# A change to a kernel

A Trainium2 kernel in raw Bass. Each change is traced through the code before it is run; then its result is given, and at the end why.

## The inputs

From the reference program:

~~~python
D_MODEL = 1024
BATCH = 1
SEQ = 128
DEPTH = 2
DEC_BATCH = 1
DEC_SEQ = 512
PAST_LEN = 128
GRID_W = 64
N_MOD = 9
D_FF = 2816
H_MLA = 8
QK_NOPE = 64
ROPE_DIM = 32
V_HD = 64
Q_LORA = 256
KV_LORA = 128
D_MLA = H_MLA * V_HD
MLA_SCALE = (QK_NOPE + ROPE_DIM) ** -0.5
H_RWKV = 4
RWKV_HD = 64
D_RWKV = H_RWKV * RWKV_HD
LORA_WA = 64
LORA_G = 128
RWKV_COLS = 3 * D_RWKV + 4 * LORA_WA + LORA_G
DECAY_SCALE = 0.6065306597126334
RWKV_GN_EPS = 64e-5
H_RET = 4
RET_DK = 64
RET_DV = 64
D_RET = H_RET * RET_DV
RET_CHUNK = 128
RET_COLS = 2 * H_RET * RET_DK + 3 * D_RET
RET_GN_EPS = 1e-5
D_MIX = D_MLA + D_RWKV + D_RET
IN_COLS = Q_LORA + KV_LORA + ROPE_DIM + RWKV_COLS + RET_COLS
ROPE_BASE = 10000.0
Q_BLOCK = 128
NORM_EPS = 1e-6
kernel_name = 'hybrid_mla_rwkv7_retention_prefix_dit_step'
_drawn_inputs = setup_inputs
def setup_inputs(seed: int = 0) -> dict:
    key = jax.random.key(seed)
    keys = jax.random.split(key, 40)
    counter = [0]
    def nk():
        kk = keys[counter[0]]
        counter[0] += 1
        return kk
    def nrm(shape, s=1.0):
        return s * jax.random.normal(nk(), shape, jnp.float32)
    def gain(shape):
        return 1.0 + nrm(shape, 0.05)
    rwkv_off = jnp.array([0.0, 0.0, 0.0, 0.0, 0.85, 1.0, 0.0, 1.0], jnp.float32)[None, :, None]
    rwkv_sc = jnp.array([0.5, 0.5, 0.5, 0.5, 0.05, 0.05, 0.1, 0.05], jnp.float32)[None, :, None]
    return {
        'x_prompt': nrm((BATCH, SEQ, D_MODEL)),
        'x_sample': nrm((DEC_BATCH, DEC_SEQ, D_MODEL)),
        'cache_mla_ckv': nrm((DEC_BATCH, DEPTH, PAST_LEN, KV_LORA)),
        'cache_mla_krope': nrm((DEC_BATCH, DEPTH, PAST_LEN, ROPE_DIM)),
        'state_rwkv': nrm((DEC_BATCH, DEPTH, 2, H_RWKV, RWKV_HD, RWKV_HD), 0.5),
        'state_ret': nrm((DEC_BATCH, DEPTH, 2, H_RET, RET_DK, RET_DV), 0.5),
        'c': nrm((DEC_BATCH, D_MODEL)),
        'c_ctx': nrm((D_MODEL,)),
        'norm_g': gain((DEPTH, 6, D_MODEL)),
        'w_mod': nrm((DEPTH, D_MODEL, N_MOD * D_MODEL), D_MODEL ** -0.5),
        'b_mod': nrm((DEPTH, N_MOD * D_MODEL), 0.02),
        'ffn_wi': nrm((DEPTH, 2, D_MODEL, 2 * D_FF), D_MODEL ** -0.5),
        'ffn_wo': nrm((DEPTH, 2, D_FF, D_MODEL), D_FF ** -0.5),
        'w_in': nrm((DEPTH, D_MODEL, IN_COLS), D_MODEL ** -0.5),
        'w_out': nrm((DEPTH, D_MIX, D_MODEL), D_MIX ** -0.5),
        'mla_norm_q': gain((DEPTH, Q_LORA)),
        'mla_norm_kv': gain((DEPTH, KV_LORA)),
        'mla_wq_up': nrm((DEPTH, Q_LORA, H_MLA * (QK_NOPE + ROPE_DIM)), Q_LORA ** -0.5),
        'mla_wkv_up': nrm((DEPTH, KV_LORA, H_MLA * (QK_NOPE + V_HD)), KV_LORA ** -0.5),
        'rwkv_mu': jax.random.uniform(nk(), (DEPTH, RWKV_COLS), jnp.float32),
        'rwkv_vec': rwkv_off + rwkv_sc * nrm((DEPTH, 8, D_RWKV)),
        'rwkv_lora_up': nrm((DEPTH, 4, LORA_WA, D_RWKV), 0.5 * LORA_WA ** -0.5),
        'rwkv_g_up': nrm((DEPTH, LORA_G, D_RWKV), LORA_G ** -0.5),
        'ret_gn': gain((DEPTH, 2, D_RET)),
    }
def setup_inputs(seed=0):
    import zlib
    import numpy as np
    out = dict(_drawn_inputs(seed))
    spreads = {}
    factors = {'cache_mla_ckv': 2.959, 'cache_mla_krope': 5.228, 'state_rwkv': 12.058, 'mla_norm_q': 8.0}
    for name, (base, spread) in spreads.items():
        noise = np.random.default_rng([zlib.crc32(name.encode()), seed]).standard_normal(out[name].shape)
        drawn = base * np.exp(spread * noise) if base else spread * noise
        out[name] = __import__('jax').numpy.asarray(drawn.astype(out[name].dtype))
    for name, factor in factors.items():
        out[name] = (out[name] * factor).astype(out[name].dtype)
    return out
~~~

## The kernel

This version passes the check below. Parts that the changes do not touch are left out, as marked.

~~~python
from contextlib import ExitStack
import numpy as np
import concourse.bass as bass
from concourse import mybir
F32 = mybir.dt.float32
F32R = mybir.dt.float32r
ALU = mybir.AluOpType
ACT = mybir.ActivationFunctionType
AX = mybir.AxisListType.X
P = 128
D = 1024
KD = D // P
DEPTH = 2
LAT, CTX, PAST = 512, 128, 128
TOK = LAT + CTX
NT = TOK // P
NL = LAT // P
D_FF = 2816
NF = D_FF // P
H_MLA, NOPE, ROPE, VHD = 8, 64, 32, 64
# ... lines 21 to 30 left out
SUBS = ("ffn", "mix", "ffn")
# ... lines 32 to 52 left out
LOW_SLOT = {"ffn": (10, 11, 13), "mix": (7, 8, 8)}
CUT_SLOT = {"ffn": (12, 14), "mix": (6, 7)}
GATE_SLOT = {"ffn": (5, 6, 7, 8), "mix": (4, 4, 5, 5)}
# ... lines 56 to 68 stand in the diff
def wa_bank(c, d):
    return 6 + d if c == 0 else (5 + 2 * d) ^ flip(c - 1)
def side_bank(c, b):
# ... lines 72 to 83 left out
        self.at, self.end = start, start + size
# ... lines 85 to 89 left out
def build(nc, i, o):
    ctx = ExitStack()
    with ctx:
        base = (nc.sbuf_base + 127) // 128 * 128
        whole = Fixed(base, nc.sbuf_usable_end - base)
        def place(name, shape, at, dt=F32):
# ... lines 96 to 133 left out
        part_hi = [place(f"part_hi{s}", [P, HK, P], r_hi + at, F32R) for s, at in enumerate(part_at)]
        part_lo = [place(f"part_lo{s}", [P, HK, P], r_lo + at, F32R) for s, at in enumerate(part_at)]
# ... lines 136 to 141 left out
        sum3_lo = [place(f"sum3_lo{k}", [P, 2, HT], at, F32R)
                   for k, at in enumerate((at_gates + s_words, r_wor + 4 * s_words))]
        sums = [place(f"sums{b}", [P, HK, HT], r_act + 4 * 5 * D + b * s_words) for b in range(2)]
        f_p1, f_p5, f_u2, f_s2 = (place(name, [P, HT], at_sg + 4 * HT * n)
                                  for n, name in enumerate(("f_p1", "f_p5", "f_u2", "f_s2")))
# ... lines 147 to 167 left out
        PS = ctx.enter_context(nc.psum_tensor("PS", [P, 8, 512], F32))
# ... lines 169 to 309 left out
        sml = keep("sml", [P, 40])
# ... lines 311 to 332 left out
        Pm = keep("Pm", [P, 2, TOK], rb)
# ... lines 334 to 338 left out
        mx = keep("mx", [P, 40], rb)
        nb = keep("nb", [P, 40], rb)
        rsum = keep("rsum", [P, 40], rb)
# ... lines 342 to 390 left out
        kk = keep("kk", [P, 2, RWW], rb)
# ... lines 392 to 403 left out
        X = [keep(f"X{d}", [P, NH, P], rq) for d in range(2)]
# ... lines 405 to 432 left out
        GN = ((yc, sqg, gst), (yc2, sqg2, gst2))
        S = {}
        def stage(name, per):
            S[name] = Stage(ctx.enter_context(nc.semaphore(name)), per)
        def series(name, per, *names):
            s_ = ctx.enter_context(nc.semaphore(name))
            for turn, one in enumerate(names):
                S[one] = Stage(s_, per, turn, len(names))
        stage("mix_columns", 16)
        stage("mla_tables", 16 * 6)
        stage("mla_weights", 16)
        stage("ret_tables", 16 * 10)
        stage("lora_tables", 16 * 6)
        stage("rwkv_tables", 16 * 2)
        stage("finish_tables", 16 * 2)
        stage("rwkv_states", 16 * 2)
        stage("mix_stored", 16 * 4)
        for name, per in (("rs_q", 3), ("kr", 3), ("kr_all", 1), ("kr_rest", 3), ("q_mm", 8), ("q_top", 8),
                          ("q_rope", 24), ("k_mm", 4), ("k_even", 4), ("k_odd", 4), ("v_mm", 6),
                          ("v_out", 6), ("s_mm", 40), ("p_exp", 40), ("pv", 40)):
            stage(name, per)
        series("probs_turned", 40, "p_T5", "p_T")
        series("probs_turned_out", 40, "pt5", "pt")
        series("squares_gained", 1, "sq_qkv", "q_gained")
        series("mean_squares", 1, "ms_q", "ms_kv")
        series("kv_latent", 1, "rc_kv", "ckv")
        series("kv_sums", 1, "ss_qkv", "rt_kv")
        series("cached_kv", 1, "co_T", "co")
        series("row_maxima", 40, "s_max", "s_bias")
        series("attended", 5, "r_inv", "o_out")
        for name, per in (("rot_mm", 4), ("rot_sin", 4), ("rot_cos", 4), ("roped", 4), ("kt_T", 5), ("kt_out", 5),
                          ("v_decayed", 5), ("kv_mm", 5), ("kv_out", 5), ("ret_chain", 12), ("rs_mm", 5), ("rs_masked", 5),
                          ("q_decayed", 4), ("ro_mm", 5), ("ret_in", 2)):
            stage(name, per)
        for name, per in (("gn_sq", 10), ("gn_scaled", 10), ("g_silu", 1), ("g_gain", 5)):
            stage(name, per)
        series("gated", 5, "g_mul", "ret_o")
        series("gn_statistics", 10, "gn_sum", "gn_mean", "gn_centred")
        stage("gn_ss", 10)
        series("gn_rstd", 10, "gn_ms", "gn_rs")
        for name, per in (("mix_constants", 5), ("nbr_sum", 9), ("own_part", 9), ("shifted", 9), ("kk_inv", 4), ("lora_act", 2)):
            stage(name, per)
        series("chunk_tensor", 5, "wa_mm", "cs_mm", "tok_T")
        series("chunk_scalar", 5, "w_tanh", "a_tanh", "decays", "p_inv", "alpha_tok", "kappa_tok")
        series("chunk_vector", 5, "w_bias", "w_sig", "a_sig", "pc", "alpha", "rho", "b_a", "beta", "rk", "beta_tok", "v_tok",
               "bv")
        series("chunk_gpsimd", 5, "kd_a", "kd", "kd_sum", "kappa")
        series("solve_products", 5, "lb_mm0", "lb_mm1", "lk_mm0", "lk_mm1", "lv_mm0", "lv_mm1")
        series("masked_products", 5, "lm40", "lm41")
        series("chunk_rows_out", 5, "lb0", "lb1", "lko0", "lko1")
# ... lines 483 to 489 stand in the diff
        stage("t10", 30)
        stage("t11", 30)
        series("solve_results", 5, "gh_mm0", "gh_mm1", "fin_mm0", "fin_mm1", "yl_mm0", "yl_mm1")
        series("gh_out", 5, "gh0", "gh1")
        series("yl", 5, "yl_out0", "yl_out1")
        series("n", 5, "n_out0", "n_out1")
        series("mt_rg", 4, "mt_out0", "rg_out0", "mt_out1", "rg_out1")
        for d in range(2):
            for name, per in (("x", 50), ("xt", 10), ("dx_mm", 25)):
                stage(name + str(d), per)
        for name, per in (("gate_mm", 5), ("gate_out", 5), ("cols_T", 6), ("cols_out", 6)):
            stage(name, per)
        series("states", 3, "st_mm", "st_out")
        series("latent_y", 4, "y_mm", "y_sum")
        series("all_columns", 2, "all_T", "all_out")
        series("rwkv_finish", 5, "y_dirs", "y_gain", "y_bonus", "rwkv_o")
        def until(eng, l, name, k):
            if S[name].per * l + k > 0:
                eng.wait_ge(S[name].sem, S[name].value(l, k))
        def PP(bank, at, n):
            return PSF[:, bank * 512 + at:bank * 512 + at + n]
        def mix_tables(sp, l):
# ... lines 512 to 514 left out
            for dst, src in ((cosm[:], i["cosm"]), (sinm[:], i["sinm"]), (wk[:], i["wk"][l]), (wv[:], i["wv"][l]),
                             (ckvT[:, 0:PAST], i["ckvc"][l]), (krT[0:ROPE, 0:PAST], i["krc"][l])):
                sp.dma_start(dst, src).then_inc(S["mla_tables"].sem, 16)
        def mix_sync(sp, l):
# ... lines 519 to 522 left out
            for dst, src in ((permT[:], i["permT"]), (dmask[:], i["dmask"]), (xi[:], i["xi"]), (zeta[:], i["zeta"]),
                             (gch[:], i["gch"]), (rgn[:], i["rgn"][l]),
                             (Rall[:, 0, 0, :, :], i["st_ret"][l][:, 0]), (Rall[:, NL - 1, 1, :, :], i["st_ret"][l][:, 1])):
                sp.dma_start(dst, src).then_inc(S["ret_tables"].sem, 16)
            until(sp, l, "q_rope", 24)
            until(sp, l, "co", 1)
            for dst, src in ((cosr[:], i["cosr"]), (sinr[:], i["sinr"])):
                sp.dma_start(dst, src).then_inc(S["ret_tables"].sem, 16)
# ... lines 531 to 536 left out
            for dst, src in ((v01[:], i["v01"][l]), (upw[:], i["upw"][l]), (upa[:], i["upa"][l]), (hsel[:], i["hsel"]),
                             (tri[:], i["tri"]), (lvl[:], i["lvl"])):
                sp.dma_start(dst, src).then_inc(S["lora_tables"].sem, 16)
            until(sp, l, "ret_o", 5)
            for dst, src in ((id64[:], i["id64"]), (mask2[:], i["mask2"])):
                sp.dma_start(dst, src).then_inc(S["rwkv_tables"].sem, 16)
            until(sp, l, "o_out", 5)
            until(sp, l, "mix_stored", 48)
            for dst, src in ((STa[:, 0, 0, :, :], i["st_rwkv"][l][:, 0]),
                             (STa[:, NL - 1, 1, :, :], i["st_rwkv"][l][:, 1])):
                sp.dma_start(dst, src).then_inc(S["rwkv_states"].sem, 16)
            until(sp, l, "wa_mm", 5)
            until(sp, l, "w_bias", 5)
            for dst, src in ((gup[:], i["gup"][l]), (v7[:], i["v7"][l])):
                sp.dma_start(dst, src).then_inc(S["finish_tables"].sem, 16)
# ... lines 552 to 555 left out
        def split(bank, rows=P):
            return ((0, 384, PSF[0:rows, bank * 512 + P:bank * 512 + 512]),
                    (384, TOK, PSF[0:rows, bank * 512 + 512:bank * 512 + 768]))
        def mix_squares(pe, l):
            until(pe, l, "sq_qkv", 1)
            pe.wait_ge(s_me, MOD_FIRST + 1 + MOD_STAGES.index(3 * l + 1))
# ... lines 562 to 568 left out
        def mix_tensor(pe, l):
            n = 3 * l + 1
            def keys(hp, b):
                for c in range(2):
                    mm = pe.matmul(PP(b, P, 384) if c == 0 else PP(b + 1, 0, 384), wk[:, hp * P:(hp + 1) * P],
# ... lines 574 to 605 left out
            vals(4, 2)
            until(pe, l, "v_out", 2)
            vals(5, 3)
# ... lines 609 to 615 stand in the diff
                else:
                    until(pe, l, "v_out", 6)
                    query_out(1)
# ... lines 619 to 627 left out
                    for a, z, dst in split(b):
                        mm = pe.matmul(dst, q, KT[0:96, h, a:z], start=True, stop=True)
                else:
# ... lines 631 to 637 stand in the diff
                    pe.transpose(PP(2 * (x_ % 2), 0, P), Pm[:, x_ % 2, 4 * P:5 * P], ident[:]).then_inc(S["p_T5"].sem, 1)
                for kt in range(4 if t < NL else 1):
# ... lines 640 to 649 stand in the diff
                        at = slice(half * 64, (half + 1) * 64)
                        mm = pe.matmul(PS[at, 5, h * VHD:(h + 1) * VHD],
                                       PT[:, x_ % 2, kt * P + half * 64:kt * P + (half + 1) * 64],
                                       V[:, kt if t < NL else 5, h * VHD:(h + 1) * VHD], start=(kt == 0),
                                       stop=(kt == nk - 1))
                mm.then_inc(S["pv"].sem, 1)
# ... lines 656 to 673 left out
            def kv(t):
# ... lines 675 to 678 left out
                for h in range(NH):
                    ft, pr = divmod(h, 2)
# ... lines 681 to 684 left out
            def ret_scores(t):
# ... lines 686 to 689 left out
                for h in range(NH):
                    ft, pr = divmod(h, 2)
                    r = slice(pr * HD, (pr + 1) * HD)
# ... lines 693 to 695 left out
            def ret_out(t):
# ... lines 697 to 700 left out
                def dst(d, h):
                    ft, pr = divmod(h, 2)
                    return PS[:, 6 + pr, (2 * d + ft) * HD:(2 * d + ft + 1) * HD]
                for d in range(2):
                    for h in range(NH):
                        for at in (slice(0, 64), slice(64, P)):
                            mm = pe.matmul(dst(d, h)[at], Sm[:, h, d, at], retv[:, t, h * HD:(h + 1) * HD],
                                           start=(d == 0 and h < 2), stop=(t == NL and d == 1 and h >= 2))
                if t < NL:
                    for d in range(2):
                        for h in range(NH):
                            ft, pr = divmod(h, 2)
                            r = slice(pr * HD, (pr + 1) * HD)
# ... lines 714 to 716 left out
            def beside(x_):
# ... lines 718 to 720 left out
                if x_ == 5:
                    query_out(7)
                    pe.transpose(PS[:, 6, 0:P], ckvT[:, PAST + LAT:PAST + TOK], ident[:])
                    pe.transpose(PS[:, 6, P:P + ROPE], mz[0:ROPE, 3, LAT:TOK], ident[0:ROPE, 0:ROPE])\
# ... lines 725 to 731 left out
                if 0 <= x_ - OUT_STEP < 2 * NT:
                    t, part = divmod(x_ - OUT_STEP, 2)
                    if part == 0:
                        ret_scores(t)
                    else:
                        ret_out(t)
                if x_ == 30:
# ... lines 739 to 749 stand in the diff
            for x_ in range(40):
                if x_ < 5:
                    if x_ in (1, 3):
# ... lines 753 to 764 left out
        def first_half_out(a_, l, q):
            n, j = 3 * l + 1, q % 2
            a_.wait_ge(s_in, u0(n) + q + 1)
            src = PP(3 * j, P, TOK)
            if q < 2 or q in (6, 7):
                dst = {0: mz[:, 0, :], 1: mz[:, 2, :], 6: rqk[:, 0, :], 7: rqk[:, 2, :]}[q]
                a_.activation(dst, src, ACT.Copy).then_inc(s_ea, 1)
            elif q < 8:
                f = {2: RW_R, 3: RW_K, 4: RW_V, 5: RW_ZW}[q]
                a_.activation(rwz[:, f, 1:1 + LAT], src[:, 0:LAT], ACT.Copy)
                a_.activation(rwz[:, f, 2 + LAT:2 + TOK], src[:, LAT:TOK], ACT.Copy).then_inc(s_ea, 1)
            elif q == 8:
                a_.activation(rwz[:, RW_ZG, 1:1 + 384], src[:, 0:384], ACT.Copy).then_inc(s_ea, 1)
# ... lines 778 to 783 left out
        def mix_scalar_ahead(a_, l, q):
# ... lines 785 to 790 left out
            if q == 7:
                until(a_, l, "sq_qkv", 1)
                for k in range(2):
                    m = a_.activation(mz[:, k, :], mz[:, k, :], ACT.Copy, scale=mcol[:, C_GQ + k:C_GQ + k + 1])
# ... lines 795 to 802 left out
        def mix_scalar(a_, l, first_cuts):
# ... lines 804 to 820 left out
            top(1, 0)
            vals(4)
# ... lines 823 to 837 stand in the diff
                    until(a_, l, "p_T5", x_ + 1)
                    a_.activation(PT[:, x_ % 2, 512:TOK], PP(2 * (x_ % 2), 0, P), ACT.Copy).then_inc(S["pt5"].sem, 1)
# ... lines 840 to 842 left out
            def beside(x_):
# ... lines 844 to 855 left out
                t, part = divmod(x_ - OUT_STEP - 2, 2)
                if part == 0 and 0 <= t < NT:
# ... lines 858 to 861 left out
                    lora_tanh(a_, l, RW_ZG)
                if x_ == 29:
# ... lines 864 to 871 stand in the diff
                if x_ < 5:
                    top(x_ + 3, 6)
# ... lines 874 to 891 left out
        def gn_square(a_, l, x_):
# ... lines 893 to 895 left out
            yc_, sqg_, _ = GN[x_ // NT]
            a_.activation(sqg_[:, x_ % 2, :], yc_[:, x_ % 2, :], ACT.Square).then_inc(S["gn_sq"].sem, 1)
        def second_half_out(v_, l, q):
# ... lines 899 to 908 left out
            elif q < 8:
                f = {2: RW_R + 1, 3: RW_K + 1, 4: RW_V + 1, 5: RW_ZA}[q]
                v_.tensor_copy(rwz[:, f, 1:1 + GA[1]], hi_)
                v_.tensor_copy(rwz[:, f, 1 + GA[1]:1 + LAT], lo_[:, 0:P])
                v_.tensor_copy(rwz[:, f, 2 + LAT:2 + TOK], lo_[:, P:2 * P]).then_inc(s_eb, 1)
            elif q == 8:
                v_.tensor_copy(rwz[:, RW_ZG, 1 + 384:1 + LAT], PS[:, 3 * j + 1, 0:P])
                v_.tensor_copy(rwz[:, RW_ZG, 2 + LAT:2 + TOK], PS[:, 3 * j + 1, P:2 * P]).then_inc(s_eb, 1)
            else:
                dst = retv if q == 11 else gts[:, :, (q - 9) * 256:(q - 8) * 256]
                v_.tensor_copy(dst[:, 2:5, :], PP(3 * j + 1, 0, 768).rearrange("p (t n) -> p t n", t=3)).then_inc(s_eb, 1)
        def gn_stats(v_, l, x_, src):
            yc_, _, gst_ = GN[x_ // NT]
            sl = x_ % 2
            v_.reduce_sum(gst_[:, sl, 0, :].rearrange("p (q r) -> p q r", r=2), src, AX).then_inc(S["gn_sum"].sem, 1)
# ... lines 924 to 926 left out
            v_.tensor_tensor(yc_[:, sl, :].rearrange("p (q r v) -> p q r v", r=2, v=HD), src,
# ... lines 928 to 930 left out
        def gn_squares(v_, l, x_):
            _, sqg_, gst_ = GN[x_ // NT]
            until(v_, l, "gn_sq", x_ + 1)
            v_.reduce_sum(gst_[:, x_ % 2, 2, :], sqg_[:, x_ % 2, :].rearrange("p (g v) -> p g v", v=HD), AX)\
                .then_inc(S["gn_ss"].sem, 1)
        def gn_scale(v_, l, x_):
            yc_, _, gst_ = GN[x_ // NT]
# ... lines 938 to 941 left out
        def mix_vector_ahead(v_, l, q):
            n = 3 * l + 1
            mm_ = lambda name, k: until(v_, l, name, k)
            if q == 8:
                mod_write(v_, MOD_STAGES.index(n), *MOD_SHARES[n])
            if q == 9:
                mm_("ss_qkv", 1)
                v_.tensor_scalar(sml[:, 0:NT], PS[:, 6, 0:NT], 1.0 / QL, NORM_EPS, ALU.mult, ALU.add)\
                    .then_inc(S["ms_q"].sem, 1)
                v_.tensor_scalar(rtmp[:], PP(6, P, TOK), 1.0 / KVL, NORM_EPS, ALU.mult, ALU.add).then_inc(S["ms_kv"].sem, 1)
# ... lines 952 to 962 left out
        def mix_vector(v_, l, first_cuts):
# ... lines 964 to 987 left out
                .then_inc(S["kr_all"].sem, 1)
            q_rope(0, 6)
# ... lines 990 to 1005 stand in the diff
                    .then_inc(S["o_out"].sem, 1)
            def rope_sin(f):
# ... lines 1008 to 1010 left out
                v_.tensor_tensor(rot[:, f % 2, :], PP(6, P, TOK), sinr[:], ALU.mult).then_inc(S["rot_sin"].sem, 1)
# ... lines 1012 to 1043 left out
            def beside(x_):
# ... lines 1045 to 1057 left out
                t, part = divmod(x_ - OUT_STEP, 2)
                if part == 0 and 0 <= t < NT:
                    masked(t)
                if part == 0 and 0 < t <= NT:
                    gn_squares(v_, l, t - 1)
                if part == 1 and 0 <= t < NT:
# ... lines 1064 to 1066 left out
                    gn_stats(v_, l, t, PS[:, 6:8, 0:256].rearrange("p r (q v) -> p q r v", v=HD))
                if part == 1 and 0 < t < NT:
                    finish(t - 1)
# ... lines 1070 to 1089 stand in the diff
            row_max(1)
# ... lines 1091 to 1102 stand in the diff
            until(po, l, "gn_ss", x_ + 1)
            po.tensor_scalar(gst_[:, x_ % 2, 2, :], gst_[:, x_ % 2, 2, :], 1.0 / HD, eps, ALU.mult, ALU.add)\
                .then_inc(S["gn_ms"].sem, 1)
            until(po, l, "gn_ms", x_ + 1)
            po.tensor_tensor(gst_[:, x_ % 2, 3, :], gst_[:, x_ % 2, 2, :], powe[:], ALU.pow).then_inc(S["gn_rs"].sem, 1)
        def mix_gpsimd(po, l):
            until(po, l, "ms_q", 1)
            po.tensor_tensor(sml[:, 8:8 + NT], sml[:, 0:NT], powe[:, 0:NT], ALU.pow).then_inc(S["rs_q"].sem, 1)
            until(po, l, "rs_q", 1)
            po.tensor_scalar(sml[:, 16:16 + NT], sml[:, 8:8 + NT], MLA_SCALE, None, ALU.mult).then_inc(S["rs_q"].sem, 2)
# ... lines 1113 to 1156 left out
        def rows(h):
            return slice((h % 2) * HD, (h % 2 + 1) * HD)
        def shift_scalar(a_, l, f):
            until(a_, l, "mix_constants", 5)
            until(a_, l, "nbr_sum", f + 1)
            a_.activation(rwz[:, f, 1:RWW - 1], rwz[:, f, 1:RWW - 1], ACT.Copy, scale=mcon[:, 0, f:f + 1])\
# ... lines 1163 to 1175 left out
        def shift_gpsimd(po, l):
# ... lines 1177 to 1181 left out
            po.tensor_scalar(sml[:, 32:34], mcol[:, C_V5:C_V5 + 2], -1.0, 1.0, ALU.mult, ALU.add)\
# ... lines 1183 to 1186 left out
            po.memset(rwz[:, :, 1 + LAT:2 + LAT], 0.0)
            po.memset(rwz[:, :, RWW - 2:RWW], 0.0).then_inc(S["mix_constants"].sem, 1)
        def key_sums(pe, l):
            until(pe, l, "kk_sq", 1)
            until(pe, l, "lora_tables", 96)
            until(pe, l, "gn_centred", 5)
            for t in range(NT):
                for ft in range(2):
# ... lines 1195 to 1208 stand in the diff
            mm.then_inc(S["kk_back"].sem, 1)
        def prep_tensor(pe, l, c, part):
            cols = slice(rw_col(c), rw_col(c) + P)
            if part == 0:
# ... lines 1213 to 1220 left out
                for d in range(2):
                    r, bank = rows(d), wa_bank(c, d)
                    pe.matmul(PS[:, bank, 0:DR], rwz[r, RW_ZW, cols], upw[r, :], start=True, stop=True)
                    for ft in range(2):
                        mm = pe.matmul(PS[:, bank, DR + ft * P:DR + (ft + 1) * P], upa[r, ft * P:(ft + 1) * P],
                                       rwz[r, RW_ZA, cols], start=True, stop=True)
                mm.then_inc(S["wa_mm"].sem, 1)
# ... lines 1228 to 1234 stand in the diff
                    for ft in range(2):
                        mm = pe.matmul(PS[:, cs_bank(c) + d, ft * 256:(ft + 1) * 256],
                                       sgw[:, d * DR + ft * P:d * DR + (ft + 1) * P], tri[:, d, :], start=True,
                                       stop=True)
                mm.then_inc(S["cs_mm"].sem, 1)
            elif part == 2:
                until(pe, l, "alpha", c + 1)
# ... lines 1242 to 1249 stand in the diff
                        pe.transpose(PS[:, side_bank(c, 0), at], E[c % 2][:, d, ft, 0, :], ident[:])
                        pe.transpose(PS[:, side_bank(c, 2), at], kd[:, d, ft, :], ident[:])
            else:
                until(pe, l, "beta", c + 1)
                until(pe, l, "rk", c + 1)
                for d in range(2):
                    for ft in range(2):
                        at = slice((2 * d + ft) * P, (2 * d + ft + 1) * P)
                        pe.transpose(PS[:, side_bank(c, 1), at], ab[:, d, ft, :], ident[:])
                for ft in range(2):
                    pe.transpose(PS[:, side_bank(c, 3), ft * P:(ft + 1) * P], rwz[:, RW_V + ft, cols], ident[:])
# ... lines 1261 to 1263 left out
        def rwkv_tensor(pe, l):
            def prep(c, part):
                prep_tensor(pe, l, c, part)
            def inner(c, which, d):
                s = c % 2
                src, name = ((ab, "lb"), (kd, "lk"))[which]
# ... lines 1270 to 1275 left out
                else:
                    until(pe, l, "o_out", 5)
# ... lines 1278 to 1281 left out
                for h in range(NH):
                    r = rows(h)
                    bank = (2 * d + h % 2 + (0 if which else 4)) ^ flip(c)
                    mm = pe.matmul(PS[:, bank, (h // 2) * 256:(h // 2 + 1) * 256],
                                   src[r, d, h // 2, :], E[s][r, d, h // 2, :, :], start=True, stop=True)
                mm.then_inc(S[f"{name}_mm{d}"].sem, 1)
            def group(bank, width, lhs, rhs):
                for h in range(NH):
                    mm = pe.matmul(PS[:, bank, h * width:(h + 1) * width], lhs(h), rhs(h), start=True, stop=True)
                return mm
            def halves_of(dst, lhs, rhs, start=True, stop=True):
                for half in (slice(0, 64), slice(64, P)):
                    mm = pe.matmul(dst[half], lhs[:, half], rhs, start=start, stop=stop)
                return mm
            def blocks(bank, lhs, rhs):
                for h in range(NH):
                    for j in range(4):
                        at = slice(j * QUAD, (j + 1) * QUAD)
# ... lines 1300 to 1302 left out
            def pairs(d):
                return [tuple(slice(j * QUAD, (j + 1) * QUAD) for j in ((2 * q, 2 * q + 1) if d == 0 else (2 * q + 1, 2 * q)))
# ... lines 1305 to 1549 left out
        def mix_turn(pe, l, t):
# ... lines 1551 to 1557 left out
            for k in range(KD):
                src = mla_o[:, t, k * P:(k + 1) * P] if k < 4 else Yls[:, t, (k - 4) * P:(k - 3) * P] if k < 6 \
# ... lines 1560 to 1573 left out
        def prep_scalar(a_, l, c, part):
            s = c % 2
            if part == 0:
                if c:
                    for d in range(2):
                        until(a_, l, f"lb_mm{d}", c)
                    until(a_, l, "tok_T", c)
                until(a_, l, "w_bias", c + 1)
                a_.activation(sgw[:], sgw[:], ACT.Tanh, scale=0.5).then_inc(S["w_tanh"].sem, 1)
                for d in range(2):
                    for ft in range(2):
                        q = 2 * d + ft
                        m = a_.activation(ab[:, d, ft, :], PS[:, wa_bank(c, d), DR + ft * P:DR + (ft + 1) * P], ACT.Tanh,
                                          bias=half[:, q:q + 1], scale=0.5)
                m.then_inc(S["a_tanh"].sem, 1)
            elif part == 1:
                until(a_, l, "cs_mm", c + 1)
                if c >= 2:
                    for d in range(2):
                        until(a_, l, f"rg_out{d}", c - 1)
                        until(a_, l, f"fin_mm{d}", c - 1)
                if c == 0:
                    until(a_, l, "ret_o", 5)
                m = a_.activation(E[s][:].rearrange("p d f e t -> p (d f e t)"), PP(cs_bank(c), 0, 1024), ACT.Exp)
                m.then_inc(S["decays"].sem, 1)
            elif part == 2:
                if c:
                    until(a_, l, "kappa", c)
                    until(a_, l, "beta", c)
                a_.activation(Pinv[:].rearrange("p d f t -> p (d f) t"),
                              PP(cs_bank(c), 0, 1024).rearrange("p (q e t) -> p q e t", q=4, e=2)[:, :, 1, :],
                              ACT.Exp, scale=-1.0).then_inc(S["p_inv"].sem, 1)
            else:
                until(a_, l, "tok_T", c + 1)
                if c >= 2:
                    for d in range(2):
                        until(a_, l, f"gh_mm{d}", c - 1)
                        until(a_, l, f"fin_mm{d}", c - 1)
                for d in range(2):
                    m = a_.activation(R[s][d][:, :, 0:HD],
                                      PS[:, side_bank(c, 0), d * DR:(d + 1) * DR].rearrange("p (h k) -> p h k", h=NH), ACT.Copy)
                m.then_inc(S["alpha_tok"].sem, 1)
                a_.activation(kptok[:, s, :, :], PS[:, side_bank(c, 2), :].rearrange("p (d n) -> p d n", d=2), ACT.Copy)\
                    .then_inc(S["kappa_tok"].sem, 1)
        def rwkv_scalar(a_, l, first_cuts):
# ... lines 1619 to 1623 left out
            def beside(lv):
# ... lines 1625 to 1628 left out
                if 0 <= t < 3:
# ... lines 1630 to 1634 left out
                    cols = slice(t * P, (t + 1) * P)
# ... lines 1636 to 1664 left out
            def diagonal(c):
                until(a_, l, "x0", 10 * c + 10)
                until(a_, l, "gh_mm0", c)
                for q in range(4):
                    at = slice(q * QUAD, (q + 1) * QUAD)
# ... lines 1670 to 1726 left out
        def key_inverses(v_, l):
            until(v_, l, "kk_inv", 2)
            v_.tensor_scalar(kn[:], kn[:], 1e-12, None, ALU.add).then_inc(S["kk_inv"].sem, 1)
            until(v_, l, "kk_inv", 3)
# ... lines 1731 to 1739 stand in the diff
        def level_packs(v_, l):
            until(v_, l, "four", 1)
            for d in range(2):
                v_.reduce_sum(packed[:, d, :, :], lvl[:, 1 - d, 2:5, :].rearrange("p l (j c) -> p l c j", c=QUAD), AX)
            v_.reduce_sum(stack32, ident[:].rearrange("p (j c) -> p c j", c=QUAD), AX).then_inc(S["packed"].sem, 1)
# ... lines 1745 to 1747 left out
        def prep_vector(v_, l, c, part):
            mm_ = lambda name, k: until(v_, l, name, k)
            s = c % 2
            cols = slice(rw_col(c), rw_col(c) + P)
            bc = lambda t: t.unsqueeze(1).broadcast_to([P, 2, 2, P])
            if part == 0:
# ... lines 1754 to 1760 left out
                for d in range(2):
                    at = slice(d * DR, (d + 1) * DR)
                    m = v_.tensor_tensor(sgw[:, at], PS[:, wa_bank(c, d), 0:DR], v01[:, at], ALU.add)
                m.then_inc(S["w_bias"].sem, 1)
            elif part == 1:
                mm_("w_tanh", c + 1)
                v_.tensor_scalar(sgw[:], sgw[:], 0.5, 0.5, ALU.mult, ALU.add).then_inc(S["w_sig"].sem, 1)
                mm_("a_tanh", c + 1)
                v_.tensor_scalar(ab[:], ab[:], 0.5, 0.5, ALU.mult, ALU.add).then_inc(S["a_sig"].sem, 1)
            elif part == 2:
# ... lines 1771 to 1774 left out
                v_.tensor_tensor(E[s][:, :, :, 0, :], E[s][:, :, :, 0, :], bc(kk[:, :, cols]), ALU.mult)\
                    .then_inc(S["alpha"].sem, 1)
            elif part == 3:
                v_.tensor_tensor(E[s][:, :, :, 1, :], E[s][:, :, :, 1, :], bc(rwz[:, RW_R:RW_R + 2, cols]), ALU.mult)\
# ... lines 1779 to 1781 left out
                v_.tensor_tensor(ab[:], ab[:], bc(kk[:, :, cols]), ALU.mult).then_inc(S["b_a"].sem, 1)
# ... lines 1783 to 1787 left out
                for ft in range(2):
                    m = v_.scalar_tensor_tensor(out=rk[:, ft, :], in0=rk[:, ft, :],
                                                scalar=mcol[:, C_V6 + ft:C_V6 + ft + 1],
                                                in1=rwz[:, RW_R + ft, cols], op0=ALU.mult, op1=ALU.mult)
                m.then_inc(S["rk"].sem, 1)
            elif part == 4:
# ... lines 1794 to 1807 left out
        def rwkv_vector(v_, l, first_cuts):
# ... lines 1809 to 1811 left out
            def prep(c, part):
                prep_vector(v_, l, c, part)
# ... lines 1814 to 1975 left out
        def rwkv_gpsimd(po, l):
            until(po, l, "mix_constants", 5)
            until(po, l, "lora_tables", 96)
            def prep(c):
                cols = slice(rw_col(c), rw_col(c) + P)
# ... lines 1981 to 2044 left out
        def mod_fold(dve, p, slot, z):
# ... lines 2046 to 2051 left out
            dve.reduce_sum(mred[:, slot:slot + 2, z, :],
                           mturn.rearrange("p (u b k) -> p u b k", u=2, k=QUAD), AX).then_inc(s_mr, 1)
# ... lines 2054 to 2069 left out
        def _(sp):
            for dst, src in ((csil, i["ccol"]), (ident, i["ident"]), (bmod, i["bmod"]), (ngc, i["ngc"])):
                sp.dma_start(dst[:], src).then_inc(s_const, 16)
            def load_wi(n, unit, j):
                l, s = divmod(n, 3)
                src = i["win"][l] if SUBS[s] == "mix" else i["wi"][2 * l + s // 2]
# ... lines 2076 to 2078 left out
                sp.dma_start(wi[:, j, :, :].rearrange("p k n -> p (k n)"),
                             src[bass.ds(unit, 1)].rearrange("a p n -> p (a n)")).then_inc(s_wi[j], 16)
# ... lines 2081 to 2100 left out
            def load_wo(n, b):
                l, s = divmod(n, 3)
                src = i["wout"][l] if SUBS[s] == "mix" else i["wo"][2 * l + s // 2]
# ... lines 2104 to 2108 left out
                sp.dma_start(wo[:, V % 2, :, :].rearrange("p k n -> p (k n)"),
                             src[b % 2][OUT_ORDER[SUBS[s]][(b // 2) % OUT_UNITS[SUBS[s]]]]).then_inc(s_wo[V % 2], 16)
# ... lines 2111 to 2149 left out
        def _(pe):
# ... lines 2151 to 2346 left out
        def _(act_):
# ... lines 2348 to 2352 left out
            def square_x(n, t):
# ... lines 2354 to 2358 left out
                act_.activation(out, x[:, t, :], ACT.Square, accum_out=stat[:, 0, t:t + 1]).then_inc(s_sq, 1)
            def h_lower(n, t):
# ... lines 2361 to 2366 left out
                for k in range(4):
                    a = act_.activation(h32[:, t % 2, k, :], PS[:, turn_bank(n, t), k * P:(k + 1) * P], ACT.Identity,
                                        bias=modc[:, shift + k, z:z + 1], scale=affA[:, k, z:z + 1])
# ... lines 2370 to 2410 left out
            def square_y(n, t):
                act_.wait_ge(s_y, 5 * n + t + 1)
                both = PSF[:, OUT_BANK[t] * 512:(OUT_BANK[t] + 2) * 512]
                act_.activation(both, both, ACT.Square, accum_out=stat[:, 2, t:t + 1]).then_inc(s_ysq, 1)
# ... lines 2415 to 2421 left out
            def sum_high(n, m):
# ... lines 2423 to 2430 left out
                if m == 3:
                    act_.wait_ge(s_mm, 2 * MOD_FIRST + MOD_STAGES.index(n) + 1)
# ... lines 2433 to 2594 left out
        def _(dve):
            dve.memset(ones[:], 1.0).then_inc(s_one, 1)
            dve.wait_ge(s_const, 16 * 4)
            dve.reduce_sum(fold[:], ident[:].rearrange("p (a f) -> p f a", f=QUAD), AX).then_inc(s_one, 1)
# ... lines 2599 to 2689 left out
            def sum_low(n, m):
                dve.wait_ge(s_sh, 4 * fast_before(n) + m)
                src = sums[(m - 1) % 2]
# ... lines 2693 to 2891 left out
        def _(pool):
# ... lines 2893 to 2963 left out
def mix_layouts(a, r):
# ... lines 2965 to 3007 left out
    tiles = lambda v: v.reshape(DEPTH, -1, P).transpose(0, 2, 1)
# ... lines 3009 to 3019 left out
        ft, rws = h // 2, slice((h % 2) * HD, (h % 2 + 1) * HD)
# ... lines 3021 to 3088 left out
~~~

## The check

Each version is built for the chip and then run in the instruction-level simulator with its race detector on. The run must end, and the outputs must be finite and agree with the reference within bounds. A version can fail by a data race, a semaphore race, a deadlock, NaN or inf, wrong values, a read of memory that it has not written, or a refusal by the build. The simulator fills memory that was never written with NaN and refuses most reads of bytes that still belong to an earlier tile. The race detector takes semaphore waits and drains, with what follows from them, as order. Queue order serves between TensorE's matmuls and transposes, except in the row-tile case below; on another engine it does not order a compute instruction's write after an earlier compute instruction's read, whatever the distance. It also counts as data races, when nothing orders them, two engines on one PSUM bank and 32-partition quadrant, reads included; two matmuls from different row tiles of one tiling mode into one bank and quadrant; and two Pool instructions in which different Q7 cores both read or both write the same 16 partitions, the cores being counted from each operand's start partition. A wait on an engine's compute instruction covers its earlier compute instructions. Most reads of SBUF or PSUM bytes last written under another tensor's name are refused, padding included.

## Change 1, to the kernel above

~~~diff
--- before.py
+++ after.py
@@ -56,13 +56,17 @@
 OUT_ORDER = {"ffn": tuple(range(NF // 2)), "mix": (0, 1, 3, 2)}
 LOAD_SLOT = {"ffn": 6, "mix": 3}
 ROT_STEP, TURN_STEP, OUT_STEP = 9, 14, 20
+TILE_ORDER = (0, 1, 4, 2, 3)
+STEPS = [(t, h) for t in TILE_ORDER for h in range(H_MLA)]
+TILE_END = {t: max(n for n, (u, _) in enumerate(STEPS) if u == t) + 1 for t in range(NT)}
+OUT_TILES = sorted(TILE_END, key=lambda t: TILE_END[t])
 RW_R, RW_K, RW_V, RW_ZW, RW_ZA, RW_ZG = 0, 2, 4, 6, 7, 8
 NRW = 9
 RWW = 644
 def rw_col(t):
     return 1 + P * t if t < NL else 2 + LAT
 C_GQ, C_GKV, C_MU, C_V4, C_V5, C_V6, C_AB, C_N = 0, 2, 3, 12, 14, 16, 18, 22
-KK_BANK = (1, 3)
+KK_BANK = (6, 7)
 STATE_BANK = (7, 5, 7)
 def flip(c):
     return 4 * (c % 2)
@@ -483,7 +487,8 @@
         series("chunk_masks", 5, "lk0", "lk1", "lbm0", "lbm1", "lkm0", "lkm1")
         series("level_tables", 1, "four", "packed", "zg_sig")
         series("key_sums", 1, "kk_sq", "kk_ss")
-        series("keys_normed", 2, "kk_back", "kk")
+        stage("kk_back", 3)
+        stage("kk", 3)
         series("horner", 15, "b_mm0", "b_mm1")
         series("lak_v", 5, "lv0", "lv1")
         series("level_lx", 25, "t1_mm0", "t1_mm1")
@@ -609,7 +614,7 @@
             query_out(0)
             query(2, 6)
             def scores(x_):
-                t, h = divmod(x_, H_MLA)
+                t, h = STEPS[x_]
                 if x_ >= 2:
                     until(pe, l, "p_exp", x_ - 1)
                     until(pe, l, "pt5", x_ - 1)
@@ -631,7 +636,7 @@
                     mm = pe.matmul(PP(b, P, P), q, KT[0:96, h, PAST + LAT:], start=True, stop=True)
                 mm.then_inc(S["s_mm"].sem, 1)
             def turn(x_):
-                t = x_ // H_MLA
+                t = STEPS[x_][0]
                 until(pe, l, "p_exp", x_ + 1)
                 until(pe, l, "pt", x_)
                 if t < NL:
@@ -640,10 +645,10 @@
                     mm = pe.transpose(PP(4, kt * P, P), Pm[:, x_ % 2, kt * P:(kt + 1) * P], ident[:])
                 mm.then_inc(S["p_T"].sem, 1 if t < NL else 2)
             def values(x_):
-                t, h = divmod(x_, H_MLA)
+                t, h = STEPS[x_]
                 until(pe, l, "pt", x_ + 1)
                 if t and h == 0:
-                    until(pe, l, "o_out", t)
+                    until(pe, l, "o_out", TILE_ORDER.index(t))
                 nk = 5 if t < NL else 1
                 for kt in range(nk):
                     for half in range(2):
@@ -739,11 +744,12 @@
                     key_sums(pe, l)
                 if x_ == 31:
                     prep_tensor(pe, l, 0, 0)
-                if x_ == 32:
-                    key_norms(pe, l, range(NL))
+                if x_ == 33:
+                    key_norms(pe, l, 0)
+                    key_norms(pe, l, 1)
                 if x_ == 34:
-                    key_norms(pe, l, (NL,))
-                if x_ == 35:
+                    key_norms(pe, l, 2)
+                if x_ == 36:
                     prep_tensor(pe, l, 0, 1)
             scores(0)
             scores(1)
@@ -823,15 +829,16 @@
             vals(5)
             top(2, 6)
             def probs(x_):
-                t = x_ // H_MLA
+                t, h = STEPS[x_]
+                c = H_MLA * t + h
                 until(a_, l, "s_bias", x_ + 1)
                 if x_ >= 2:
                     until(a_, l, "p_T", x_ - 1)
                 w = TOK if t < NL else P
-                a_.activation(Pm[:, x_ % 2, 0:w], PP(2 * (x_ % 2), P, w), ACT.Exp, bias=nb[:, x_:x_ + 1],
-                              scale=sml[:, 16 + t:17 + t], accum_out=rsum[:, x_:x_ + 1]).then_inc(S["p_exp"].sem, 1)
+                a_.activation(Pm[:, x_ % 2, 0:w], PP(2 * (x_ % 2), P, w), ACT.Exp, bias=nb[:, c:c + 1],
+                              scale=sml[:, 16 + t:17 + t], accum_out=rsum[:, c:c + 1]).then_inc(S["p_exp"].sem, 1)
             def pt(x_):
-                t = x_ // H_MLA
+                t = STEPS[x_][0]
                 if x_ >= 2:
                     until(a_, l, "pv", x_ - 1)
                 if t < NL:
@@ -864,8 +871,8 @@
                     key_squares(a_, l)
                 if x_ == 32:
                     prep_scalar(a_, l, 0, 0)
-                if x_ in (35, 36):
-                    prep_scalar(a_, l, 0, x_ - 34)
+                if x_ in (36, 37):
+                    prep_scalar(a_, l, 0, x_ - 35)
             until(a_, l, "rs_q", 3)
             probs(0)
             for x_ in range(40):
@@ -990,16 +997,17 @@
             q_rope(1, 0)
             q_rope(2, 6)
             def row_max(x_):
-                t = x_ // H_MLA
+                t, h = STEPS[x_]
+                c = H_MLA * t + h
                 mm_("s_mm", x_ + 1)
-                v_.reduce_max(mx[:, x_:x_ + 1], PP(2 * (x_ % 2), P, TOK if t < NL else P), AX).then_inc(S["s_max"].sem, 1)
+                v_.reduce_max(mx[:, c:c + 1], PP(2 * (x_ % 2), P, TOK if t < NL else P), AX).then_inc(S["s_max"].sem, 1)
                 mm_("s_max", x_ + 1)
-                v_.tensor_scalar(nb[:, x_:x_ + 1], mx[:, x_:x_ + 1], sml[:, 16 + t:17 + t], -1.0, ALU.mult, ALU.mult)\
+                v_.tensor_scalar(nb[:, c:c + 1], mx[:, c:c + 1], sml[:, 16 + t:17 + t], -1.0, ALU.mult, ALU.mult)\
                     .then_inc(S["s_bias"].sem, 1)
             def out(t):
-                mm_("pv", 8 * (t + 1))
+                mm_("pv", TILE_END[t])
                 v_.reciprocal(rinv[:, 8 * t:8 * t + 8], rsum[:, 8 * t:8 * t + 8]).then_inc(S["r_inv"].sem, 1)
-                mm_("r_inv", t + 1)
+                mm_("r_inv", OUT_TILES.index(t) + 1)
                 v_.tensor_tensor(mla_o[:, t, :].rearrange("p (h v) -> p h v", v=VHD),
                                  PS[:, 5, :].rearrange("p (h v) -> p h v", v=VHD),
                                  rinv[:, 8 * t:8 * t + 8].unsqueeze(2).broadcast_to([P, H_MLA, VHD]), ALU.mult)\
@@ -1070,20 +1078,18 @@
                 if x_ == 30:
                     key_roots(v_, l)
                 if x_ == 31:
-                    key_inverses(v_, l)
                     prep_vector(v_, l, 0, 0)
                     finish(NT - 1)
                 if x_ == 32:
-                    keys_normed(v_, l, 0)
-                if x_ == 34:
+                    key_inverses(v_, l)
+                if x_ in (33, 34, 35):
+                    keys_normed(v_, l, x_ - 33)
+                if x_ == 35:
                     prep_vector(v_, l, 0, 1)
-                if x_ == 35:
-                    keys_normed(v_, l, 1)
-                if x_ in (36, 37):
-                    prep_vector(v_, l, 0, x_ - 34)
-                if x_ == 38:
+                if x_ in (37, 38):
+                    prep_vector(v_, l, 0, x_ - 35)
+                if x_ == 39:
                     level_packs(v_, l)
-                if x_ == 39:
                     zg_sigmoid(v_, l)
             until(v_, l, "rs_q", 3)
             row_max(0)
@@ -1091,12 +1097,13 @@
             for x_ in range(40):
                 if x_ < 5:
                     q_rope(x_ + 3, 6)
-                if x_ and x_ % 8 == 0:
-                    out(x_ // 8 - 1)
+                for t in OUT_TILES:
+                    if x_ == TILE_END[t]:
+                        out(t)
                 if x_ + 2 < 40:
                     row_max(x_ + 2)
                 beside(x_)
-            out(4)
+            out(OUT_TILES[-1])
             rwkv_vector(v_, l, first_cuts)
         def gn_pool(po, l, x_, eps):
             gst_ = GN[x_ // NT][2]
@@ -1195,14 +1202,16 @@
                     at = 4 * t + 2 * ft
                     mm = pe.matmul(PS[:, 6, at:at + 2], kk[:, ft, rw_col(t):rw_col(t) + P], hsel[:], start=True, stop=True)
             mm.then_inc(S["kk_ss"].sem, 1)
-        def key_norms(pe, l, tiles):
-            if tiles[0] == 0:
+        def key_norms(pe, l, part):
+            if part == 0:
                 until(pe, l, "kk_inv", 4)
-            else:
+                until(pe, l, "w_bias", 1)
+                until(pe, l, "a_tanh", 1)
+            if part == 2:
                 until(pe, l, "kk", 1)
             for ft in range(2):
-                for t in tiles:
-                    bank, at = (KK_BANK[ft], t * P) if t < NL else (KK_BANK[0], ft * P)
+                for t in range(2 * part, min(2 * part + 2, NT)):
+                    bank, at = KK_BANK[part % 2], 256 * ft + t % 2 * P
                     for h in (2 * ft, 2 * ft + 1):
                         mm = pe.matmul(PS[rows(h), bank, at:at + P], kn[:, 4 * t + h:4 * t + h + 1].broadcast_to([P, HD]),
                                        ident[:], start=True, stop=True)
@@ -1228,7 +1237,7 @@
             elif part == 1:
                 until(pe, l, "w_sig", c + 1)
                 if c == 0:
-                    until(pe, l, "a_tanh", 1)
+                    until(pe, l, "kk", 3)
                 if c:
                     until(pe, l, "lko0", c)
                 for d in range(2):
@@ -1242,8 +1251,6 @@
                 until(pe, l, "kappa", c + 1)
                 until(pe, l, "decays", c + 1)
                 until(pe, l, "p_inv", c + 1)
-                if c == 0:
-                    until(pe, l, "kk", 2)
                 for d in range(2):
                     for ft in range(2):
                         at = slice((2 * d + ft) * P, (2 * d + ft + 1) * P)
@@ -1731,9 +1738,10 @@
             v_.reciprocal(kn[:], kn[:]).then_inc(S["kk_inv"].sem, 1)
         def keys_normed(v_, l, part):
             until(v_, l, "kk_back", part + 1)
-            cols = slice(rw_col(0), rw_col(0) + LAT) if part == 0 else slice(rw_col(NL), rw_col(NL) + P)
+            width = 2 * P if part < 2 else P
+            cols = slice(rw_col(2 * part), rw_col(2 * part) + width)
             for ft in range(2):
-                src = PS[:, KK_BANK[ft], :] if part == 0 else PS[:, KK_BANK[0], ft * P:(ft + 1) * P]
+                src = PS[:, KK_BANK[part % 2], 256 * ft:256 * ft + width]
                 m = v_.scalar_tensor_tensor(out=kk[:, ft, cols], in0=rwz[:, RW_K + ft, cols],
                                             scalar=mcol[:, C_V4 + ft:C_V4 + ft + 1], in1=src, op0=ALU.mult, op1=ALU.mult)
             m.then_inc(S["kk"].sem, 1)
~~~

### Trace

1. The hunks in order.
 - Constants: `TILE_ORDER`, `STEPS`, `TILE_END`, `OUT_TILES` are added; `KK_BANK` goes from (1, 3) to (6, 7).
 - Semaphores: the pair `kk_back`/`kk`, formerly a series on one semaphore, becomes two stages of 3.
 - PE: `scores`, `turn`, `values` take (t, h) from `STEPS`. `beside` puts key_norms 0 and 1 at 33, 2 at 34, and prep part 1 at 36.
 - ACT: `probs` indexes `nb`, `rsum` by c = 8t+h; `pt` takes t from `STEPS`; prep parts 1 and 2 move to 36 and 37.
 - DVE: `row_max`, `out`, the out loop and the beside schedule change.
 - `key_norms` and `keys_normed` work in three parts in banks 6 and 7. PE part 1 waits `kk` 3 instead of `a_tanh`; PE part 2 loses its `kk` wait.

2. Step table. Steps 0-7 are tile 0, 8-15 tile 1, 16-23 tile 4, 24-31 tile 2, 32-39 tile 3. `TILE_END` is {0:8, 1:16, 4:24, 2:32, 3:40}, and `OUT_TILES` is [0,1,4,2,3], equal to `TILE_ORDER`. DVE calls out(0) at x=8, out(1) at 16, out(4) at 24, out(2) at 32, and out(3) after the loop. `r_inv` is waited at index+1 = 1..5, the order of its increments.

3. Bank 5 reuse. `values(16)` is tile 4, h=0, and waits `o_out` 2, that is out(0) and out(1). `values(24)` waits 3 (out(4)) and `values(32)` waits 4. Each is the drain of the tile just before, so no head is overwritten early. out(t) waits `pv` of 8, 16, 24, 32, 40, which covers the accumulation it reads.

4. Columns of `mx`, `nb`, `rsum`: c = 8t+h runs over 0..39 once each. out(4) reads rsum 32..39, written by steps 16..23; `pv` 24 follows those exps through `p_T` and `pt`. Writer and reader agree, so this closes.

5. Does the +2 increment of a context step break the shared semaphore in mid-run? Latent steps add `p_T5` 1 then `p_T` 1, and context steps add `p_T` 2, so step j ends at 2j+2 whatever the order. After step 23 the count is 48, and step 24's `p_T5` is 49. `scores(18)` waits `pt5` 17, met only when the ACT copy of step 16 adds its increments; the copy line for context steps is left out, but the earlier order already ran `scores(34)` behind a context step 32 with this same wait. It needs turn(16) and values(14), no more than what a latent step's copy needs. No new cycle.

6. Score banks. A context step writes `PP(b, P, P)` only; the exp and the max read width P. A following latent step rewrites banks b and b+1 after `p_exp` x-1 and `pt5` x-1. `p_exp` follows `s_bias` and so the DVE read. Closed. Pm is rewritten after `p_T` x-1, and PT after `pv` x-1, both by step number. A context step writes only the first 128 columns, which are the ones read; the next latent step writes all 640 before reading them.

7. Are the inputs of context scores ready at step 16? Q of all tokens is made head by head and K by pairs of heads; the `v_out` 6 wait stands ahead of `scores`, and tile 0 has passed through all eight heads. `sml[:, 16+t]` is complete by `rs_q` 3. The query slice line is left out; nothing printed ties readiness to step 32.

8. Why banks 1 and 3 were given up: they were idle while the context tile was last; now tile 3 fills them at 32..39. Banks 6 and 7 were written by prep part 0 at x=31 (`wa_bank(0, d)` = 6+d), read by DVE (`w_bias`) and ACT (`a_tanh`). key_norms(0) waits `kk_inv` 4, `w_bias` 1 and `a_tanh` 1, and key_norms(1) follows on the same queue. The earlier key-sum read of bank 6 precedes `kk_inv` 4. The Trainium skill warns that two engines on one bank and quadrant collide even at different addresses; these waits keep them apart.

9. Geometry. Part 0 (tiles 0,1) uses bank 6 at 0,128 for ft=0 and 256,384 for ft=1. Part 1 (tiles 2,3) uses bank 7 likewise. Part 2 (tile 4) uses bank 6 at 0 and 256. `keys_normed` reads 256·ft with width 256, 256, 128. kk columns are 1..256, 257..512, 514..641, as `rw_col` gives 1, 257, 514. All 128 partitions are filled by the two heads of each ft. Each matmul has start and stop set and never accumulates, so cleared written-bits do no harm. K is 128 throughout, so there is one row tile. The DVE instruction has one PSUM tensor input, which is legal.

10. Reuse of bank 6: key_norms(2) waits `kk` 1, the DVE's last read of part 0. keys_normed(1) then reads bank 7 while PE writes bank 6, different banks. Prep part 1 waits `kk` 3 before the cumulative sums. `cs_bank(0)` is left out; a free adjacent pair at old x=35 could only be 6 and 7, and all their readers are covered: `w_bias` and `a_tanh` by PE's wait at 33, the normed reads by `kk` 3.

11. Removed waits. `a_tanh` in part 1 was already taken by PE in key_norms(0). `kk` 2 in part 2 is implied by PE's own `kk` 3. In the old series back and kk alternated; now two backs come before the first kk, and two separate semaphores allow it: kk_back 1,2,3 and kk 1,2,3, each bumped by one engine, three per layer.

12. Does the schedule deadlock? PE at 33 needs DVE through 32 and ACT through 32. DVE 31 does prep part 0 (PE 31), and DVE 32 first waits `pv` 32 in out(2), then `s_mm` 35, then does key_inverses. A lag of one across an out already exists: ret_out(2) at PE 25 needs masked(2) from DVE 24, behind an out waiting `pv` 24. ACT 32 needs `w_bias` from DVE 31. DVE 33 and 34 need PE 33; PE 34 needs DVE 33; DVE 35 needs PE 34 and ACT 32; PE 36 needs DVE 35; ACT 36 needs PE 36; DVE 37 needs ACT 36. All point backward or to the same step in a consistent direction.

13. key_inverses now follows prep_vector part 0 on DVE. Would PE part 0 wait for `kk_inv` 3 or 4, making a cycle? Its waits are left out. The bank is released by key_roots at 30, while key_inverses touches only `kn`, so a wait on the bank does not need 3 or 4.

14. DVE read of kk in alpha: it needs `decays`, which ACT raises after `cs_mm`, which PE raises after `kk` 3. So kk is ordered complete by waits. `level_packs` then `zg_sigmoid` at 39 keep their series order.

15. Ending: tile 3 leaves banks 0..3 in use, where formerly only 0 and 2 were. Later PE work on those banks follows turn(39), which waits `p_exp` 40, and values(39), which waits `pt` 40; `inner` for c=0 also waits `o_out` 5. The state loads wait `o_out` 5. Whether any buffer written in steps 32..39 overlays keys or values of latent tiles depends on left-out placement; the visible writers E and STa wait `ret_o` 5 and `o_out` 5.

16. Weighing. No fault is found in the printed lines. The riskiest new access is key_norms(0) into bank 6 while the low-rank products are still being read; `until(pe, l, "w_bias", 1)` and `until(pe, l, "a_tanh", 1)` close it. What remains is left-out placement and waits. The forecast is a pass.

Verdict before the run: it passes the check (chance of passing: 85 in 100).

### Result

The version passed the check. It also gave the right result on a Trainium2 chip.

## Why change 1 passed

A near version failed with a data race:

~~~text
PsumBankConflict: PSUM bank conflict (core 0): PE WRITE(PS) and the earlier Activation READ(PS) both use PSUM bank 1, partitions 0-31, and nothing orders them: the earlier instruction is Activation instruction #465 and engine PE is only synchronized with Activation instructions through #463.
Prior Instruction I-24809 : ACT Activation wait:S[probs_turned]>=66 out=[dt.float32@Pm_146_set:[[1280, 128], [1, 640]], dt.float32@rsum_152_set+26:[[40, 128], [1, 1]]] in=[dt.float32@PS_set+128:[[4096, 128], [1, 640]], dt.float32@nb_151_set+26:[[40, 128], [1, 1]], dt.float32@sml_131_set+19:[[40, 128], [1, 1]], 0] func=ActivationFunctionType.Exp  update:S[p_exp]++1
[cut]
~~~

From that version to this one (the hunks that bear on the fault; 5 others are left out):

~~~diff
--- before.py
+++ after.py
@@ -67,5 +67,5 @@
     return 1 + P * t if t < NL else 2 + LAT
 C_GQ, C_GKV, C_MU, C_V4, C_V5, C_V6, C_AB, C_N = 0, 2, 3, 12, 14, 16, 18, 22
-KK_BANK = (1, 3)
+KK_BANK = (6, 7)
 STATE_BANK = (7, 5, 7)
 def flip(c):
@@ -744,7 +745,10 @@
                 if x_ == 31:
                     prep_tensor(pe, l, 0, 0)
-                if x_ in (33, 34, 36):
-                    key_norms(pe, l, (33, 34, 36).index(x_))
-                if x_ == 35:
+                if x_ == 33:
+                    key_norms(pe, l, 0)
+                    key_norms(pe, l, 1)
+                if x_ == 34:
+                    key_norms(pe, l, 2)
+                if x_ == 36:
                     prep_tensor(pe, l, 0, 1)
             scores(0)
@@ -1204,12 +1204,13 @@
             mm.then_inc(S["kk_ss"].sem, 1)
         def key_norms(pe, l, part):
-            if part:
-                until(pe, l, "kk", part)
-            else:
+            if part == 0:
                 until(pe, l, "kk_inv", 4)
-                until(pe, l, "o_out", OUT_TILES.index(NL) + 1)
+                until(pe, l, "w_bias", 1)
+                until(pe, l, "a_tanh", 1)
+            if part == 2:
+                until(pe, l, "kk", 1)
             for ft in range(2):
                 for t in range(2 * part, min(2 * part + 2, NT)):
-                    bank, at = KK_BANK[ft], 256 + t % 2 * P
+                    bank, at = KK_BANK[part % 2], 256 * ft + t % 2 * P
                     for h in (2 * ft, 2 * ft + 1):
                         mm = pe.matmul(PS[rows(h), bank, at:at + P], kn[:, 4 * t + h:4 * t + h + 1].broadcast_to([P, HD]),
@@ -1743,5 +1742,5 @@
             cols = slice(rw_col(2 * part), rw_col(2 * part) + width)
             for ft in range(2):
-                src = PS[:, KK_BANK[ft], 256:256 + width]
+                src = PS[:, KK_BANK[part % 2], 256 * ft:256 * ft + width]
                 m = v_.scalar_tensor_tensor(out=kk[:, ft, cols], in0=rwz[:, RW_K + ft, cols],
                                             scalar=mcol[:, C_V4 + ft:C_V4 + ft + 1], in1=src, op0=ALU.mult, op1=ALU.mult)
~~~

The context tile now occupies steps 16 to 23, so steps 32 to 39 are latent tile 3. The fragile place is the bank used by `key_norms` from step 33. Banks 1 and 3 used to be idle then; now every score strip of tile 3 runs into one of the two, columns 0 to 255.

The near version kept `KK_BANK = (1, 3)` and wrote at `256 + t % 2 * P`. Its guard `until(pe, l, "o_out", OUT_TILES.index(NL) + 1)` is `o_out` 3, which covers tiles 0, 1 and 4 only. The message's ACT read has `rsum+26` and `sml+19`: tile 3, head 2, step 34. It reads columns 128 to 767 from bank 0, hence 0 to 255 of bank 1. The PE write, likely `key_norms` part 0 or 1 (the message names no PE instruction), takes columns 256 and up. Disjoint columns do not help: the check's text and the Trainium skill's PSUM page count the bank and quadrant.

Here `KK_BANK = (6, 7)` leaves the score banks, and `until(pe, l, "w_bias", 1)` with `until(pe, l, "a_tanh", 1)` orders the writes after the reads of `wa_bank(0, d)`, banks 6 and 7. Part 2 rewrites bank 6 only after `until(pe, l, "kk", 1)`.

The trace in hindsight. The forecast was right. Step 8 decided it: it saw that tile 3 fills banks 1 and 3 at steps 32 to 39 and closed banks 6 and 7 by the two waits. Step 10 closed the reuse of bank 6.



Steps 5, 7, 10, 13 and 15 lean on left-out lines: the context copy, the query slice, `cs_bank`, the waits of part 0 and the buffer placement. The pass settles the doubts of deadlock, early reads and overlays for this schedule in the simulator; the right result on the chip is reported separately. The message's wait of 66 for step 34 agrees with step 5's count, `p_T` 33 at two increments a step.

To carry over. When steps are reordered, list which PSUM banks the steps now beside each side computation use, and check by bank and quadrant, not by column. A scratch bank that was idle in the old order and is in use in the new one needs a move, or order (by waits, say) both after its last readers and ahead of its next users.
